# A change to a kernel

A Trainium2 kernel in Tile for eight cores. Each change is traced through the code before it is run; then its result is given, and at the end why.

## The inputs

From the reference program:

~~~python
D_MODEL = 1024
BATCH = 1
SEQ = 1024
DEPTH = 1
MEM_LEN = 256
RET_HEADS = 8
RET_DK = 64
RET_DV = 64
RET_CHUNK = 128
RET_WIDTH = RET_HEADS * RET_DV
RET_THETA_BASE = 10000.0
DIFF_HEADS = 4
DIFF_DQK = 64
DIFF_DV = 2 * DIFF_DQK
DIFF_WIDTH = DIFF_HEADS * DIFF_DV
Q_BLOCK = 128
MIX_WIDTH = RET_WIDTH + DIFF_WIDTH
RET_QK_COLS = RET_HEADS * RET_DK
DIFF_QK_COLS = DIFF_HEADS * 2 * DIFF_DQK
IN_SIZES = (RET_QK_COLS, RET_QK_COLS, RET_WIDTH, RET_WIDTH, DIFF_QK_COLS, DIFF_QK_COLS, DIFF_WIDTH)
IN_COLS = 2 * RET_QK_COLS + 2 * RET_WIDTH + 2 * DIFF_QK_COLS + DIFF_WIDTH
XATTN_HEADS = 4
XATTN_DH = D_MODEL // XATTN_HEADS
FFN_HIDDEN = -(-(8 * D_MODEL) // (3 * 256)) * 256
EPS = 1e-6
kernel_name = "hymba_retention_diffattn_memxattn_swiglu"
_drawn_inputs = setup_float32
def setup_float32(seed: int = 0) -> dict:
    key = jax.random.key(0)
    ks = jax.random.split(key, 24)
    f32 = jnp.float32
    def w(k, shape, fan_in):
        return jax.random.normal(k, shape, f32) * (fan_in ** -0.5)
    def gain(k, shape):
        return 1.0 + 0.02 * jax.random.normal(k, shape, f32)
    L = DEPTH
    return {
        "x": jax.random.normal(ks[0], (BATCH, SEQ, D_MODEL), f32),
        "mem": jax.random.normal(ks[1], (BATCH, MEM_LEN, D_MODEL), f32),
        "norm_mix": gain(ks[2], (L, D_MODEL)),
        "w_in": w(ks[3], (L, D_MODEL, IN_COLS), D_MODEL),
        "diff_q_gain": gain(ks[4], (L, DIFF_DQK)),
        "diff_k_gain": gain(ks[5], (L, DIFF_DQK)),
        "diff_lambda": 0.1 * jax.random.normal(ks[6], (L, 4, DIFF_DQK), f32),
        "diff_subln": gain(ks[7], (L, DIFF_DV)),
        "group_scale": gain(ks[8], (L, MIX_WIDTH)),
        "w_out": w(ks[9], (L, MIX_WIDTH, D_MODEL), MIX_WIDTH),
        "norm_x": gain(ks[10], (L, D_MODEL)),
        "norm_mem": gain(ks[11], (L, D_MODEL)),
        "xq": w(ks[12], (L, D_MODEL, D_MODEL), D_MODEL),
        "xkv": w(ks[13], (L, D_MODEL, 2 * D_MODEL), D_MODEL),
        "xq_gain": gain(ks[14], (L, XATTN_DH)),
        "xk_gain": gain(ks[15], (L, XATTN_DH)),
        "xo": w(ks[16], (L, D_MODEL, D_MODEL), D_MODEL),
        "norm_ffn": gain(ks[17], (L, D_MODEL)),
        "w_gate": w(ks[18], (L, D_MODEL, FFN_HIDDEN), D_MODEL),
        "w_up": w(ks[19], (L, D_MODEL, FFN_HIDDEN), D_MODEL),
        "w_down": w(ks[20], (L, FFN_HIDDEN, D_MODEL), FFN_HIDDEN),
    }
def setup_float32(seed=0):
    import zlib
    import numpy as np
    out = dict(_drawn_inputs(seed))
    spreads = {}
    factors = {'diff_q_gain': 6.183,
     'diff_k_gain': 5.316,
     'diff_subln': 5.216,
     'group_scale': 4.805,
     'norm_x': 8.0,
     'norm_mem': 8.0,
     'xq_gain': 8.0,
     'xk_gain': 8.0,
     'norm_ffn': 13.698}
    for name, (base, spread) in spreads.items():
        noise = np.random.default_rng([zlib.crc32(name.encode()), seed]).standard_normal(out[name].shape)
        drawn = base * np.exp(spread * noise) if base else spread * noise
        out[name] = __import__('jax').numpy.asarray(drawn.astype(out[name].dtype))
    for name, factor in factors.items():
        out[name] = (out[name] * factor).astype(out[name].dtype)
    return out
def setup_inputs():
    return {k: jnp.asarray(v).astype(jnp.bfloat16) for k, v in setup_float32(0).items()}
~~~

## The kernel

This version passes the check below. Parts that the changes do not touch are left out, as marked.

~~~python
import numpy as np
import ml_dtypes
import concourse.bass as bass
import concourse.tile as tile
from concourse import mybir
F32, F32R, F16, BF16 = mybir.dt.float32, mybir.dt.float32r, mybir.dt.float16, mybir.dt.bfloat16
ACTF = mybir.ActivationFunctionType
ALU = mybir.AluOpType
AX = mybir.AxisListType
EPS = 1e-6
ALL = ("core_a", "core_b", "hbm")
def input_shard_spec():
# ... lines 13 to 18 left out
def _tables():
# ... lines 20 to 26 left out
    tab = np.zeros((8, 64, 4, 1024), np.float64)
    for h in range(8):
        lg = np.log1p(-(2.0 ** (-5.0 - h)))
        gq = np.exp(lg * (pos - 512))
        gk = np.exp(-lg * (pos - 512)) * 64 ** -0.5
        tab[h, :, 0], tab[h, :, 1] = c * gq, c * gk
        tab[h, :, 2], tab[h, :, 3] = s * gq, s * gk
    return tab.astype(ml_dtypes.bfloat16)
def _consts():
    i = np.arange(128)
    ident = np.eye(128)
    blk = np.zeros((128, 128))
    for m in range(64):
        blk[(m + 32) % 64, m] = 1.0
    blk[64:, 64:] = 1.0 / 64
    bias = np.where(i[None, :] > i[:, None], -1e30, 0.0)
    m01 = (i[:, None] <= i[None, :]).astype(np.float64)
    return np.stack([ident, blk, bias, m01], 1).astype(ml_dtypes.bfloat16)
def kernel(tc, ins, outs):
    nc = tc.nc
    out = outs[0]
# ... lines 48 to 54 stand in the diff
    V, S, P, GP, SP = nc.vector, nc.scalar, nc.tensor, nc.gpsimd, nc.sync
    pid = SP.partition_id()
    from contextlib import ExitStack
    with ExitStack() as es:
        es.enter_context(tc.manual_schedule())
        pool = es.enter_context(tc.sbuf_pool(name="sb", bufs=1))
        wk = es.enter_context(tc.sbuf_pool(name="wk", bufs=2))
# ... lines 62 to 74 stand in the diff
            w = mm_tile()
            for _ in range(n):
                P.matmul(w[:], lhsT=id_b, rhs=cst[:].rearrange("p a b -> p (a b)"), start=True, stop=True)
        def gate(dst, src):
            GP.tensor_copy(out=dst, in_=src)
        x_own = T([128, 1024], BF16, "x_own")
        SP.dma_start(out=x_own[:], in_=ins["x"][0, :, :])
        gmr = E([8, 128], BF16, "gmr")
        S.dma_start(out=gmr[:], in_=ins["norm_mix"][0, :].rearrange("(a b) -> a b", b=128))
        cst = T([128, 4, 128], BF16, "cst")
# ... lines 85 to 98 stand in the diff
                 (192, 2560, 64, pid * 64), (256, 1024, 64, pid * 64),
                 (320, 3072, 128, (pid // 2) * 128), (448, 1536, 64, pid * 64)]
        def load_win(sel):
# ... lines 102 to 107 stand in the diff
        diff_r = T([128, 8, 128], F16, "diff_r")
        h2T = hT
        a_r1 = T([128, 8, 256], BF16, "a_r1")
        a_r2 = T([128, 8, 96], BF16, "a_r2")
        OC = [(0, 256), (256, 256), (512, 256), (768, 256)]
        ybuf = hT[:].rearrange("p a b c -> p (a b c)").bitcast(BF16)
        y_all = [ybuf[:, 8 * c0:8 * c0 + 8 * n].rearrange("p (r n) -> p r n", n=n) for c0, n in OC]
        shared = [hT, kv_all, ret_r, diff_r, a_r1, a_r2]
        cc = es.enter_context(tc.collective(replica_groups=G, shared_outs=[t[:] for t in shared], sems=20))
        sem_i = iter(cc.sems)
        def bcast(dst, src, **kw):
# ... lines 119 to 126 stand in the diff
            S.activation(out=r[:], in_=ss, func=ACTF.Ln, bias=epsb[:], scale=1.0 / n)
            S.activation(out=r[:], in_=r[:], func=ACTF.Exp, scale=-0.5)
            return r
# ... lines 130 to 140 stand in the diff
        V.scalar_tensor_tensor(out=jx, in0=x_own[:, 512:1024], scalar=1.0, in1=x_own[:, 512:1024], op0=ALU.mult, op1=ALU.mult,
                               accum_out=ssx[:, 1:2])
        sx = T([128, 1], F32, "sx")
        V.tensor_tensor(out=sx[:], in0=ssx[:, 0:1], in1=ssx[:, 1:2], op=ALU.add)
        rx = rstd_of(sx[:], 1024, "rx")
# ... lines 146 to 151 stand in the diff
            for k in range(4):
                P.transpose(tp[:, k, :], xn[:, 512 * hh + 128 * k:512 * hh + 128 * k + 128], id_h[:])
            for k in range(4):
                kk = 4 * hh + k
                if hh == 0:
                    V.tensor_scalar(out=hT_own[:, kk, :], in0=tp[:, k, :], scalar1=gmix[:, kk:kk + 1], scalar2=None, op0=ALU.mult)
                else:
                    S.activation(out=hT_own[:, kk, :], in_=tp[:, k, :], func=ACTF.Copy, scale=gmix[:, kk:kk + 1])
        for k0, k1 in ((0, 2), (4, 6), (2, 4), (6, 8)):
            bcast(hT[:, k0:k1, :, :], hT_own[:, k0:k1, :], repeat="R p k f -> S p k R f")
# ... lines 162 to 178 stand in the diff
        wgu1 = T([128, 8, 2, 256], BF16, "wgu1")
        wgu2 = T([128, 8, 2, 96], BF16, "wgu2")
        def load_w(t, name, j):
            SP.dma_start(out=t[:, 2 * j:2 * j + 2, :], in_=ins[name][0, 256 * j:256 * j + 256, :].rearrange("(k p) c -> p k c", p=128))
        for j in range(4):
            load_w(w_out, "w_out", j)
        for j in range(4):
            load_w(xq, "xq", j)
        id_r = T([128, 128], F32R, "id_r")
# ... lines 188 to 212 stand in the diff
            U = E([128, 512], F32R, "U", bufs=2)
            dr = E([128, 512], F32, "dr", bufs=2)
# ... lines 215 to 253 stand in the diff
        P.transpose(g_ps[:], gr[:, :], cst[0:64, 0, 0:64])
        gains = T([128, 64], F32, "gains")
        V.tensor_copy(out=gains[:], in_=g_ps[:])
        gnx, gnm, gnf, ggrp = (gains[:, 8 * i:8 * i + 8] for i in range(4))
# ... lines 258 to 278 stand in the diff
            if sp is None:
                sp = s_tile()
            for c in range(0, n, 512):
                w = min(512, n - c)
                last = c + w == n
                P.matmul(sp[:, c:c + w], lhsT=QD[:, 128 * i:128 * i + 128], rhs=KT[:, c:c + w], start=True, stop=not last)
                if last:
                    P.matmul(sp[:, n - 128:n], lhsT=id_b, rhs=bias_b, start=False, stop=True)
            nm = E([128, 1], F32, "nm", bufs=3)
            V.tensor_reduce(out=nm[:], in_=sp[:, 0:n], axis=AX.X, op=ALU.max, negate=True)
            pr = E([128, 1024], F16, "pr", bufs=3)
            l = E([128, 1], F32, "l", bufs=4)
            S.activation(out=pr[:, 0:n], in_=sp[:, 0:n], func=ACTF.Exp, bias=nm[:], accum_out=l[:])
            dst_[i] = [pr, l]
        def db(i):
            pr, l = dst_[i]
            pp_ = mm_tile((128, 8, 128), F16)
            for j in range(i + 1):
                P.transpose(pp_[:, j, :], pr[:, 128 * j:128 * j + 128], id_h[:])
            pt = E([128, 8, 128], F16, "pt", bufs=2)
# ... lines 299 to 304 stand in the diff
            ops = mm_tile((128, 128))
            for j in range(i + 1):
                P.matmul(ops[:], lhsT=pt[:, j, :], rhs=vsb[:, j, 64:192], start=(j == 0), stop=(j == i))
            S.activation(out=diff_s[:, i, :], in_=ops[:], func=ACTF.Copy, scale=rl[:])
# ... lines 309 to 327 stand in the diff
                for m in range(n + 1):
                    P.matmul(rp[:, n, :], lhsT=krow[:, m, :], rhs=vsb[:, m, 0:64], start=(m == 0), stop=(m == n))
            S.activation(out=rs[0:64, :, :], in_=rp[0:64, :, :], func=ACTF.Copy)
        def ret_o():
            op_ = mm_tile((128, 8, 64))
            for n in range(8):
                P.matmul(op_[:, n, :], lhsT=stm[:, n, :], rhs=vsb[:, n, 0:64], start=True, stop=(n == 0))
                if n > 0:
                    P.matmul(op_[:, n, :], lhsT=QR[:, 128 * n:128 * n + 128], rhs=rs[:, n - 1, :], start=False, stop=True)
            sq = rgc
            S.activation(out=sq[:], in_=op_[:], func=ACTF.Square)
            o1 = E([128, 8, 64], F32, "o1")
            V.tensor_tensor(out=o1[:], in0=op_[:], in1=sg[:], op=ALU.mult)
            R["o"], R["sq"] = o1, sq
        def ret_fin():
            so = E([128, 8], F32, "so")
            V.tensor_reduce(out=so[:], in_=R["sq"][:], axis=AX.X, op=ALU.add)
            ro = rstd_of(so[:], 64, "ro", 8)
            R["ro"] = ro
        def ret_send():
            V.tensor_tensor(out=ret_s[:], in0=R["o"][:], in1=R["ro"][:].unsqueeze(2).to_broadcast([128, 8, 64]), op=ALU.mult)
            bcast(ret_r[:], ret_s[:], rearrange="R p S f -> S p R f")
        def sigmoid_gate():
            e = rgc
            S.activation(out=e[:], in_=rgc[:], func=ACTF.Exp, scale=-1.0)
            S.activation(out=e[:], in_=e[:], func=ACTF.Ln, bias=1.0)
            S.activation(out=e[:], in_=e[:], func=ACTF.Exp, scale=-1.0)
            GP.tensor_tensor(out=sg[:], in0=e[:], in1=vsb[:, :, 192:256], op=ALU.mult)
# ... lines 356 to 364 left out
        def memory_kv():
# ... lines 366 to 372 left out
            kvp = mm_tile()
            for b in range(2):
                for k in range(8):
                    P.matmul(kvp[:, 256 * b:256 * b + 256], lhsT=mT[:, k, 128 * b:128 * b + 128], rhs=xg[:, k, :], start=(k == 0), stop=(k == 7))
            R["kvp"] = kvp
        def memory_kv2():
            rm, kvp = R["rm"], R["kvp"]
            kvr = L([128, 2, 256], F32, "kvr")
            for b in range(2):
                S.activation(out=kvr[:, b, :], in_=kvp[:, 256 * b:256 * b + 256], func=ACTF.Copy, scale=rm[:, b:b + 1])
            ssk = T([128, 2], F32, "ssk")
            for b in range(2):
                S.activation(out=junk[:, 0:256], in_=kvr[:, b, :], func=ACTF.Square, accum_out=ssk[:, b:b + 1])
            rk_ = rstd_of(ssk[:], 256, "rk_", 2)
            kn = L([128, 2, 256], F16, "kn")
            for b in range(2):
# ... lines 389 to 394 stand in the diff
                    P.transpose(ktp[:, dh, 128 * b:128 * b + 128], kn[:, b, 128 * dh:128 * dh + 128], id_h[:])
            kv_own = T([128, 512], F16, "kv_own")
            V.scalar_tensor_tensor(out=kv_own[:], in0=ktp[:].rearrange("p a b -> p (a b)"), scalar=flag[:, 0:1], in1=vraw[:],
                                   op0=ALU.mult, op1=ALU.add)
# ... lines 399 to 466 stand in the diff
            P.transpose(mp[:, k, :], ret_r[:, 2 * k:2 * k + 2, :].rearrange("p a b -> p (a b)"), id_h[:])
        for k in range(4):
            V.tensor_scalar(out=mixT[:, k, :], in0=mp[:, k, :], scalar1=ggrp[:, k:k + 1], scalar2=None, op0=ALU.mult)
        memory_kv()
        gate(wgu1[0:1, 0, 0, 0:1], diff_r[0:1, 0, 0:1])
        for i, k in enumerate(("w_gate", "w_up")):
            src = ins[k][0, :, :].rearrange("(k p) c -> p k c", p=128)
            SP.dma_start(out=wgu1[:, :, i, :], in_=src[:, :, 0:256])
            SP.dma_start(out=wgu2[:, :, i, :], in_=src[:, :, 256:352])
        early.__exit__(None, None, None)
# ... lines 477 to 495 stand in the diff
            else:
                V.scalar_tensor_tensor(out=jd[:, 1, :], in0=dd[:, h, :], scalar=1.0, in1=dd[:, h, :], op0=ALU.mult, op1=ALU.mult,
                                       accum_out=sd[:, h:h + 1])
        rd = rstd_of(sd[:], 128, "rd", 4)
        for h in range(4):
            V.tensor_scalar(out=dn[:, h, :], in0=dd[:, h, :], scalar1=rd[:, h:h + 1], scalar2=None, op0=ALU.mult)
        mps = [mm_tile((128, 2, 128), F16) for _ in range(2)]
        for h in range(4):
            P.transpose(mps[h // 2][:, h % 2, :], dn[:, h, :], id_h[:])
        for h in range(2):
# ... lines 506 to 539 stand in the diff
            gate(wd1[0:1, 2 * r, 0:1], on)
# ... lines 541 to 552 stand in the diff
            qn = L([128, 256], F16, "qn", bufs=2)
            V.tensor_scalar(out=qn[:], in0=qp[:], scalar1=rq[:], scalar2=None, op0=ALU.mult)
            X["q", h] = qn
        def xT(h):
            qtp = mm_tile((128, 2, 128), F16)
            for d in range(2):
                P.transpose(qtp[:, d, :], X["q", h][:, 128 * d:128 * d + 128], id_h[:])
            qT = L([128, 2, 128], F16, "qT", bufs=2)
            for d in range(2):
                V.tensor_scalar(out=qT[:, d, :], in0=qtp[:, d, :], scalar1=gqk[:, d:d + 1], scalar2=None, op0=ALU.mult)
            X["qT", h] = qT
        def xS(h):
            sp = mm_tile((128, 256))
            for d in range(2):
                P.matmul(sp[:], lhsT=X["qT", h][:, d, :], rhs=kv_all[:, h, 256 * d:256 * d + 256], start=(d == 0), stop=(d == 1))
            nm = L([128, 1], F32, "xnm", bufs=2)
            V.tensor_reduce(out=nm[:], in_=sp[:], axis=AX.X, op=ALU.max, negate=True)
# ... lines 570 to 572 left out
            X["p", h] = pr, l
        def xU(h):
            pr, l = X["p", h]
            rl = L([128, 1], F32, "xrl", bufs=2)
            V.reciprocal(rl[:], l[:])
            pn = L([128, 256], F16, "xpn", bufs=2)
            V.tensor_scalar(out=pn[:], in0=pr[:], scalar1=rl[:], scalar2=None, op0=ALU.mult)
            ptp = mm_tile((128, 2, 128), F16)
            for d in range(2):
                P.transpose(ptp[:, d, :], pn[:, 128 * d:128 * d + 128], id_h[:])
            pT = L([128, 2, 128], F16, "xpT", bufs=2)
            V.tensor_copy(out=pT[:], in_=ptp[:])
            X["pT", h] = pT
        def xV(h):
            otp = mm_tile((128, 2, 128))
            for dv in range(2):
                for kb in range(2):
# ... lines 590 to 627 stand in the diff
        S.preload_act_table(ACTF.Silu)
        for k0, k1 in ((0, 2), (4, 6), (2, 4), (6, 8)):
            bcast(h2T[:, k0:k1, :, :], h2own[:, k0:k1, :], repeat="R p k f -> S p k R f")
        warm(10)
        a1 = L([128, 8, 256], BF16, "a1")
        a2 = L([128, 8, 96], BF16, "a2")
        aT = L([128, 22, 128], BF16, "aT")
        def glu(gp, at, b, n):
            sl = T([128, 256], F32, "sl", p=wk)
            S.activation(out=sl[:, 0:n], in_=gp[:, 0:n], func=ACTF.Silu)
            V.tensor_tensor(out=at[:, b, :], in0=gp[:, n:2 * n], in1=sl[:, 0:n], op=ALU.mult)
        def a_transpose(c0, src, n):
            tpa = mm_tile((128, 8, 128), BF16)
            flat = src[:].rearrange("p a b -> p (a b)")
            for c in range(n):
                o = 128 * (c0 % 16 + c)
                P.transpose(tpa[:, c, :], flat[:, o:o + 128], id_b)
            V.tensor_copy(out=aT[:, c0:c0 + n, :], in_=tpa[:, 0:n, :])
        gps = [mm_tile() for _ in range(4)]
        for ki, k in enumerate(KORD):
            for b in range(4):
                P.matmul(gps[b][:], lhsT=h2T[:, k, b, :], rhs=wgu1[:, k, :, :].rearrange("p a b -> p (a b)"), start=(ki == 0), stop=(ki == 7))
        for b in range(4):
            glu(gps[b][:], a1, b, 256)
        for r in range(6, 8):
            load_wd1(r, a1[0:1, 0, 0:1])
        for r in range(8):
            q0, row, left = 96 * r, 352 * r + 256, 96
            while left:
                c, p0 = q0 // 128, q0 % 128
                n = min(left, 128 - p0)
# ... lines 659 to 665 stand in the diff
        bcast(a_r1[:], a1[:], rearrange="R p S f -> S p R f")
        for b in range(8):
            gp = mm_tile()
            for k in range(8):
                P.matmul(gp[:, 0:192], lhsT=h2T[:, k, b, :], rhs=wgu2[:, k, :, :].rearrange("p a b -> p (a b)"), start=(k == 0), stop=(k == 7))
            glu(gp[:], a2, b, 96)
            if b in (5, 7):
                a_transpose(4 * b - 20, a_r1, 8)
        bcast(a_r2[:], a2[:], rearrange="R p S f -> S p R f")
        ob = out[0, :, :].rearrange("(r p) c -> p r c", p=128)
        for i, (c0, n) in enumerate(OC):
            dp = mm_tile((128, n))
            for k in range(22):
# ... lines 679 to 681 left out
                P.matmul(dp[:], lhsT=aT[:, k, :], rhs=w, start=(k == 0), stop=(k == 21))
# ... lines 683 to 686 left out
~~~

## The check

Each version is built for the chip and then run in the instruction-level simulator with its race detector on. The run must end, and the outputs must be finite and agree with the reference within bounds. A version can fail by a data race, a semaphore race, a deadlock, NaN or inf, wrong values, a read of memory that it has not written, or a refusal by the build. The simulator fills memory that was never written with NaN and refuses most reads of bytes that still belong to an earlier tile. Tile gives a tile its slot at its first write; tiles of one tag take their slots in the order in which the code first writes them, while other ready work may be reordered; a deadlock over slots is found when the kernel is built. The race detector takes semaphore waits and drains, with what follows from them, as order. Queue order serves between TensorE's matmuls and transposes, except in the row-tile case below; on another engine it does not order a compute instruction's write after an earlier compute instruction's read, whatever the distance. It also counts as data races, when nothing orders them, two engines on one PSUM bank and 32-partition quadrant, reads included; two matmuls from different row tiles of one tiling mode into one bank and quadrant; and two Pool instructions in which different Q7 cores both read or both write the same 16 partitions, the cores being counted from each operand's start partition. A wait on an engine's compute instruction covers its earlier compute instructions. Most reads of SBUF or PSUM bytes last written under another tensor's name are refused, padding included.

## Change 1, to the kernel above

~~~diff
--- before.py
+++ after.py
@@ -48,7 +48,9 @@
     G = [list(range(8))]
     t_tab = nc.inline_tensor(_tables(), name="tab_rot")
     t_const = nc.inline_tensor(_consts(), name="tab_const")
-    fl = np.zeros((8, 128, 2), np.float32)
+    fl = np.zeros((8, 128, 4), np.float32)
+    fl[0::2, :, 2] = 1.0
+    fl[1::2, :, 3] = 1.0
     fl[:4, :, 0] = 1.0
     fl[4:, :, 1] = 1.0
     t_flag = nc.inline_tensor(fl, name="tab_flag")
@@ -62,13 +64,15 @@
         early = tc.sbuf_pool(name="early", bufs=1)
         ep = early.__enter__()
         epsum = tc.psum_pool(name="pse", bufs=1)
-        PS = {"p": epsum.__enter__(), "mm": 2, "S": 3}
+        PS = {"p": epsum.__enter__(), "mm": 8, "S": 0}
         def T(shape, dt, name, p=pool, **kw):
             return p.tile(shape, dt, name=name, **kw)
         def E(shape, dt, name, **kw):
             return ep.tile(shape, dt, name=name, **kw)
         def mm_tile(shape=(128, 512), dt=F32):
             return PS["p"].tile(list(shape), dt, name="mm", tag="mm", bufs=PS["mm"])
+        def y_tile():
+            return PS["p"].tile([128, 512], F32, name="yps", tag="y", bufs=2)
         def s_tile(shape=(128, 1024)):
             return PS["p"].tile(list(shape), F32, name="Sps", tag="S", bufs=PS["S"])
         def warm(n):
@@ -85,14 +89,9 @@
         S.dma_start(out=cst[:], in_=t_const[:, :, :])
         S.preload_act_table_set("natural_log_exp_and_others")
         gr = E([64, 128], BF16, "gr")
+        epsb = T([128, 1], F32, "epsb")
+        GP.memset(epsb[:], EPS)
         GP.memset(gr[:], 1.0)
-        GP.dma_start(out=gr[45:46, 64:128], in_=ins["diff_q_gain"][0:1, :])
-        GP.dma_start(out=gr[46:47, 64:128], in_=ins["diff_k_gain"][0:1, :])
-        for i, k in enumerate(["norm_x", "norm_mem", "norm_ffn", "group_scale"]):
-            GP.dma_start(out=gr[8 * i:8 * i + 8, :], in_=ins[k][0, :].rearrange("(a b) -> a b", b=128))
-        GP.dma_start(out=gr[40:41, :], in_=ins["diff_subln"][0:1, :])
-        GP.dma_start(out=gr[41:43, :], in_=ins["xq_gain"][0, :].rearrange("(a b) -> a b", b=128))
-        GP.dma_start(out=gr[43:45, :], in_=ins["xk_gain"][0, :].rearrange("(a b) -> a b", b=128))
         win = E([128, 8, 512], BF16, "win")
         wsrc = ins["w_in"][0, :, :].rearrange("(k p) c -> p k c", p=128)
         wcols = [(0, 0, 64, pid * 64), (64, 2048, 64, pid * 64), (128, 512, 64, pid * 64),
@@ -102,6 +101,13 @@
             for dst, src, n, off in sel:
                 SP.dma_start(out=win[:, :, dst:dst + n], in_=wsrc[:, :, bass.ds(off + src, n)])
         load_win(wcols[:4])
+        SP.dma_start(out=gr[45:46, 64:128], in_=ins["diff_q_gain"][0:1, :])
+        SP.dma_start(out=gr[46:47, 64:128], in_=ins["diff_k_gain"][0:1, :])
+        for i, k in enumerate(["norm_x", "norm_mem", "norm_ffn", "group_scale"]):
+            SP.dma_start(out=gr[8 * i:8 * i + 8, :], in_=ins[k][0, :].rearrange("(a b) -> a b", b=128))
+        SP.dma_start(out=gr[40:41, :], in_=ins["diff_subln"][0:1, :])
+        SP.dma_start(out=gr[41:43, :], in_=ins["xq_gain"][0, :].rearrange("(a b) -> a b", b=128))
+        SP.dma_start(out=gr[43:45, :], in_=ins["xk_gain"][0, :].rearrange("(a b) -> a b", b=128))
         hT = T([128, 8, 8, 128], F16, "hT")
         kv_all = T([128, 8, 512], F16, "kv_all")
         ret_r = T([128, 8, 64], F16, "ret_r")
@@ -119,8 +125,6 @@
             sem = next(sem_i)
             inc = cc.remote_dma_broadcast_einops(dst, src, remote_sem=sem, **kw)
             cc.wait_inc(sem, inc, acquire=[dst])
-        epsb = T([128, 1], F32, "epsb")
-        GP.memset(epsb[:], EPS)
         junk = T([128, 1024], BF16, "junk")
         def rstd_of(ss, n, name, cols=1):
             r = T([128, cols], F32, name, p=wk)
@@ -130,11 +134,6 @@
         id_b, bias_b, m01 = cst[:, 0, :], cst[:, 2, :], cst[:, 3, :]
         id_h = T([128, 128], F16, "id_h")
         V.tensor_copy(out=id_h[:], in_=id_b)
-        warm(6)
-        gm_ps = mm_tile((128, 8), BF16)
-        P.transpose(gm_ps[:], gmr[:], cst[0:8, 0, 0:8])
-        gmix = T([128, 8], F32, "gmix")
-        V.tensor_copy(out=gmix[:], in_=gm_ps[:])
         ssx = T([128, 2], F32, "ssx")
         jx = junk[:, 512:1024]
         S.activation(out=junk[:, 0:512], in_=x_own[:, 0:512], func=ACTF.Square, accum_out=ssx[:, 0:1])
@@ -146,6 +145,11 @@
         xn = E([128, 1024], F16, "xn")
         for hh in range(2):
             V.tensor_scalar(out=xn[:, 512 * hh:512 * hh + 512], in0=x_own[:, 512 * hh:512 * hh + 512], scalar1=rx[:], scalar2=None, op0=ALU.mult)
+        gm_ps = mm_tile((128, 8), BF16)
+        P.transpose(gm_ps[:], gmr[:], cst[0:8, 0, 0:8])
+        warm(3)
+        gmix = T([128, 8], F32, "gmix")
+        V.tensor_copy(out=gmix[:], in_=gm_ps[:])
         hT_own = T([128, 8, 128], F16, "hT_own")
         for hh in range(2):
             tp = mm_tile((128, 4, 128), F16)
@@ -162,17 +166,17 @@
         KORD = (0, 1, 4, 5, 2, 3, 6, 7)
         gate(win[0:1, 0, 256:257], hT_own[0:1, 7, 0:1])
         load_win(wcols[4:])
+        flag = T([128, 4], F32, "flag")
+        SP.dma_start(out=flag[:], in_=t_flag[bass.ds(pid, 1), :, :].rearrange("o p f -> (o p) f"))
+        lamt = T([128, 4, 64], BF16, "lamt")
+        SP.dma_start(out=lamt[:].rearrange("p a b -> p (a b)"),
+                     in_=ins["diff_lambda"][0:1, :, :].rearrange("o a b -> o (a b)").to_broadcast([128, 256]))
         tab = E([64, 4, 1024], BF16, "tab")
         SP.dma_start(out=tab[:], in_=t_tab[bass.ds(pid, 1), :, :, :].rearrange("o p a f -> (o p) a f"))
         mem = E([128, 2, 1024], BF16, "mem")
         SP.dma_start(out=mem[:], in_=ins["mem"][0, :, :].rearrange("(b p) d -> p b d", p=128))
         xkv = E([128, 8, 256], BF16, "xkv")
         SP.dma_start(out=xkv[:], in_=ins["xkv"][0, :, :].rearrange("(k p) c -> p k c", p=128))
-        flag = T([128, 2], F32, "flag")
-        SP.dma_start(out=flag[:], in_=t_flag[bass.ds(pid, 1), :, :].rearrange("o p f -> (o p) f"))
-        lamt = T([128, 4, 64], BF16, "lamt")
-        SP.dma_start(out=lamt[:].rearrange("p a b -> p (a b)"),
-                     in_=ins["diff_lambda"][0:1, :, :].rearrange("o a b -> o (a b)").to_broadcast([128, 256]))
         w_out = T([128, 8, 1024], BF16, "w_out")
         xq = T([128, 8, 1024], BF16, "xq")
         xo = T([128, 8, 1024], BF16, "xo")
@@ -188,25 +192,37 @@
         V.tensor_copy(out=id_r[:], in_=id_b)
         blk_r = E([128, 128], F32R, "blk_r")
         V.tensor_copy(out=blk_r[:], in_=cst[:, 1, :])
-        QR = E([128, 1024], F32R, "QR")
+        QR = E([128, 1024], BF16, "QR")
+        KR = E([128, 1024], BF16, "KR")
         QD = E([128, 1024], F32R, "QD")
         KT = E([128, 1024], F32R, "KT")
-        GP.memset(QR[64:128, :].bitcast(F32), 0.0)
+        GP.memset(QR[64:128, :], 0.0)
+        GP.memset(KR[64:128, :], 0.0)
+        GP.memset(KT[0:64, :].bitcast(F32), 0.0)
         GP.memset(QD[0:64, :].bitcast(F32), 0.0)
         krow = E([128, 8, 128], BF16, "krow")
         GP.memset(krow[:, :, 64:128], 0.0)
-        rs = E([128, 7, 64], F32R, "rs")
-        GP.memset(rs[64:128, :, :].bitcast(F32), 0.0)
+        rs = E([128, 7, 64], BF16, "rs")
+        GP.memset(rs[64:128, :, :], 0.0)
         vsb = E([128, 8, 256], F16, "vsb")
         ret_s = T([128, 8, 64], F16, "ret_s")
         diff_s = T([128, 8, 128], F16, "diff_s")
-        warm(7)
-        qk_ = [s_tile() for t in range(2)]
-        qk = [[qk_[t][:, 512 * hf:512 * hf + 512] for hf in range(2)] for t in range(2)]
+        warm(5)
+        qk = [[mm_tile() for hf in range(2)] for t in range(2)]
         for ki, k in enumerate(KORD):
             for t in range(2):
                 for hf in range(2):
-                    P.matmul(qk[t][hf], lhsT=win[:, k, 128 * t:128 * t + 128], rhs=hT[:, k, 4 * hf:4 * hf + 4, :], start=(ki == 0), stop=(ki == 7))
+                    P.matmul(qk[t][hf][:], lhsT=win[:, k, 128 * t:128 * t + 128], rhs=hT[:, k, 4 * hf:4 * hf + 4, :], start=(ki == 0), stop=(ki == 7))
+        msc = T([128, 1], F32, "msc")
+        def lambda_const():
+            lp = T([128, 2, 64], F32, "lp")
+            ls = T([128, 2], F32, "ls")
+            V.tensor_tensor(out=lp[:], in0=lamt[:, 0:4:2, :], in1=lamt[:, 1:4:2, :], op=ALU.mult)
+            V.tensor_reduce(out=ls[:], in_=lp[:], axis=AX.X, op=ALU.add)
+            S.activation(out=ls[:], in_=ls[:], func=ACTF.Exp)
+            V.tensor_tensor(out=msc[:], in0=ls[:, 1:2], in1=ls[:, 0:1], op=ALU.subtract)
+            V.tensor_scalar(out=msc[:], in0=msc[:], scalar1=-0.2, scalar2=flag[:, 3:4], op0=ALU.add, op1=ALU.mult)
+            V.tensor_tensor(out=msc[:], in0=msc[:], in1=flag[:, 2:3], op=ALU.add)
         Us, Ds, p2s = {}, {}, {}
         def u_evac(t, hf):
             tp_ = qk[t][hf]
@@ -215,39 +231,40 @@
             S.activation(out=U[0:64, :], in_=tp_[0:64, :], func=ACTF.Copy)
             S.activation(out=U[64:128, :], in_=tp_[64:128, :], func=ACTF.Square)
             V.tensor_copy(out=dr[64:128, :], in_=tp_[64:128, :])
-            cs = slice(512 * hf, 512 * hf + 512)
-            dst = QR if t == 0 else KT
-            GP.tensor_tensor(out=dst[0:64, cs], in0=U[0:64, :].bitcast(F32), in1=tab[:, t, cs], op=ALU.mult)
-            Us[t, hf], Ds[t, hf] = U, dr
+            t1 = E([64, 512], F32, "t1", bufs=2)
+            GP.tensor_tensor(out=t1[:], in0=U[0:64, :].bitcast(F32), in1=tab[:, t, 512 * hf:512 * hf + 512], op=ALU.mult)
+            Us[t, hf], Ds[t, hf] = (U, t1), dr
         def u_blk(t, hf):
             p2s[t, hf] = mm_tile()
-            P.matmul(p2s[t, hf][:], lhsT=blk_r[:], rhs=Us[t, hf][:], start=True, stop=True)
+            P.matmul(p2s[t, hf][:], lhsT=blk_r[:], rhs=Us[t, hf][0][:], start=True, stop=True)
         def u_fin(t, hf):
             cs = slice(512 * hf, 512 * hf + 512)
             p2 = p2s[t, hf]
-            U, dr = Us[t, hf], Ds[t, hf]
+            (U, t1), dr = Us[t, hf], Ds[t, hf]
             lnt = E([128, 512], F32, "lnt", bufs=2)
             S.activation(out=lnt[64:128, :], in_=p2[64:128, :], func=ACTF.Ln, bias=epsb[64:128, :])
             S.activation(out=lnt[64:128, :], in_=lnt[64:128, :], func=ACTF.Exp, scale=-0.5)
             u = E([64, 512], F32, "u", bufs=2)
             V.tensor_tensor(out=u[:], in0=p2[0:64, :], in1=tab[:, 2 + t, cs], op=ALU.mult)
-            dst = QR if t == 0 else KT
-            GP.tensor_tensor(out=dst[0:64, cs], in0=dst[0:64, cs].bitcast(F32), in1=u[:], op=ALU.add)
+            dst = QR if t == 0 else KR
+            GP.tensor_tensor(out=dst[0:64, cs], in0=t1[:], in1=u[:], op=ALU.add)
             dst = QD if t == 0 else KT
             gn = gqd if t == 0 else gains[:, 46:47]
             V.scalar_tensor_tensor(out=dst[64:128, cs], in0=dr[64:128, :], scalar=gn[64:128, 0:1], in1=lnt[64:128, :],
                                    op0=ALU.mult, op1=ALU.mult)
-        def v_mm(b2, vp):
-            for b in range(2):
-                for k in range(8):
-                    P.matmul(vp[:, b, :], lhsT=hT[:, k, 2 * b2 + b, :], rhs=win[:, k, 256:512], start=(k == 0), stop=(k == 7))
-        def v_evac(b2, vp, eng):
+        vps = {}
+        def v_mm(b):
+            if b % 2 == 0:
+                vps[b // 2] = mm_tile((128, 2, 256))
+            vp = vps[b // 2]
+            for k in range(8):
+                P.matmul(vp[:, b % 2, :], lhsT=hT[:, k, b, :], rhs=win[:, k, 256:512], start=(k == 0), stop=(k == 7))
+        def v_evac(b2, eng):
             if eng == "S":
-                S.activation(out=vsb[:, 2 * b2:2 * b2 + 2, :], in_=vp, func=ACTF.Copy)
+                S.activation(out=vsb[:, 2 * b2:2 * b2 + 2, :], in_=vps[b2][:], func=ACTF.Copy)
             else:
-                V.tensor_copy(out=vsb[:, 2 * b2:2 * b2 + 2, :], in_=vp)
-        vs = s_tile((128, 2, 2, 256))
-        v_mm(0, vs[:, 0])
+                V.tensor_copy(out=vsb[:, 2 * b2:2 * b2 + 2, :], in_=vps[b2][:])
+        v_mm(0)
         u_evac(0, 0)
         u_evac(1, 0)
         g_ps = mm_tile((128, 64), BF16)
@@ -258,21 +275,31 @@
         gqd = T([128, 1], F32, "gqd")
         V.tensor_scalar(out=gqd[:], in0=gains[:, 45:46], scalar1=0.125, scalar2=None, op0=ALU.mult)
         u_blk(0, 0)
+        v_mm(1)
         u_fin(0, 0)
-        v_mm(1, vs[:, 1])
         u_blk(1, 0)
-        v_evac(0, vs[:, 0], "V")
+        lambda_const()
+        v_mm(2)
+        u_fin(1, 0)
         u_evac(0, 1)
-        u_fin(1, 0)
-        v_evac(1, vs[:, 1], "V")
         u_evac(1, 1)
-        vs2 = s_tile((128, 2, 2, 256))
-        v_mm(2, vs2[:, 0])
+        v_evac(0, "V")
+        v_mm(3)
         u_blk(0, 1)
+        v_mm(4)
         u_fin(0, 1)
-        v_mm(3, vs2[:, 1])
         u_blk(1, 1)
-        v_evac(2, vs2[:, 0], "S")
+        v_mm(5)
+        u_fin(1, 1)
+        v_evac(1, "V")
+        v_mm(6)
+        v_evac(2, "S")
+        v_mm(7)
+        v_evac(3, "S")
+        epsum.__exit__(None, None, None)
+        epsum = tc.psum_pool(name="psd", bufs=1, reuse_waits="tile")
+        PS["p"] = epsum.__enter__()
+        PS["mm"], PS["S"] = 4, 2
         dst_ = {}
         def da(i, sp=None):
             n = 128 * (i + 1)
@@ -299,6 +326,7 @@
             V.tensor_copy(out=pt[:, 0:i + 1, :], in_=pp_[:, 0:i + 1, :])
             rl = E([128, 1], F32, "rl", bufs=3)
             V.reciprocal(rl[:], l[:])
+            V.tensor_tensor(out=rl[:], in0=rl[:], in1=msc[:], op=ALU.mult)
             dst_[i] = [pt, rl]
         def dc(i):
             pt, rl = dst_[i]
@@ -309,19 +337,17 @@
         stm = E([128, 8, 128], F16, "stm")
         R = {}
         def ret_k():
-            kp = mm_tile((128, 8, 64))
+            kp = mm_tile((128, 8, 128), BF16)
             for n in range(8):
-                P.matmul(kp[:, n, :], lhsT=KT[:, 128 * n:128 * n + 128], rhs=id_r[:, 0:64], start=True, stop=True)
-            S.activation(out=krow[:, :, 0:64], in_=kp[:], func=ACTF.Copy)
-        def ret_s_():
-            sps = s_tile()
-            for hf in range(2):
-                sp = sps[:, 512 * hf:512 * hf + 512]
-                for i in range(4):
-                    n = 4 * hf + i
-                    P.matmul(sp[:, 128 * i:128 * i + 128], lhsT=KT[:, 128 * n:128 * n + 128], rhs=QR[:, 128 * n:128 * n + 128], start=True, stop=True)
-                V.tensor_tensor(out=stm[:, 4 * hf:4 * hf + 4, :], in0=sp.rearrange("p (a b) -> p a b", a=4),
-                                in1=m01.unsqueeze(1).to_broadcast([128, 4, 128]), op=ALU.mult)
+                P.transpose(kp[:, n, :], KR[:, 128 * n:128 * n + 128], id_b)
+            S.activation(out=krow[:, :, 0:64], in_=kp[:, :, 0:64], func=ACTF.Copy)
+        def ret_s_(hf):
+            sp = mm_tile()
+            for i in range(4):
+                n = 4 * hf + i
+                P.matmul(sp[:, 128 * i:128 * i + 128], lhsT=KR[:, 128 * n:128 * n + 128], rhs=QR[:, 128 * n:128 * n + 128], start=True, stop=True)
+            V.tensor_tensor(out=stm[:, 4 * hf:4 * hf + 4, :], in0=sp[:].rearrange("p (a b) -> p a b", a=4),
+                            in1=m01.unsqueeze(1).to_broadcast([128, 4, 128]), op=ALU.mult)
         def ret_r_():
             rp = mm_tile((128, 7, 64))
             for n in range(7):
@@ -389,6 +415,9 @@
                 V.tensor_scalar(out=kn[:, b, :], in0=kvr[:, b, :], scalar1=rk_[:, b:b + 1], scalar2=None, op0=ALU.mult)
             vraw = L([128, 512], F16, "vraw")
             GP.tensor_scalar(out=vraw[:], in0=kvr[:].rearrange("p a b -> p (a b)"), scalar1=flag[:, 1:2], scalar2=None, op0=ALU.mult)
+            R["kn"], R["vraw"] = kn, vraw
+        def memory_send():
+            kn, vraw = R["kn"], R["vraw"]
             ktp = mm_tile((128, 2, 256), F16)
             for b in range(2):
                 for dh in range(2):
@@ -399,68 +428,57 @@
             bcast(kv_all[:], kv_own[:], repeat="R p f -> S p R f")
         gqk = T([128, 2], F32, "gqk")
         gdiff = T([128, 4], F32, "gdiff")
-        neglam = T([128, 1], F32, "neglam")
         def small_consts():
             GP.tensor_scalar(out=gqk[:], in0=gains[:, 41:43], scalar1=1.0 / 16, scalar2=None, op0=ALU.mult)
             GP.tensor_tensor(out=gqk[:], in0=gqk[:], in1=gains[:, 43:45], op=ALU.mult)
             GP.tensor_scalar(out=gdiff[:], in0=ggrp[:, 4:8], scalar1=gains[:, 40:41], scalar2=None, op0=ALU.mult)
             GP.tensor_scalar(out=gdiff[:], in0=gdiff[:], scalar1=0.8, scalar2=None, op0=ALU.mult)
-            lp = T([128, 2, 64], F32, "lp")
-            ls = T([128, 2], F32, "ls")
-            V.tensor_tensor(out=lp[:], in0=lamt[:, 0:4:2, :], in1=lamt[:, 1:4:2, :], op=ALU.mult)
-            V.tensor_reduce(out=ls[:], in_=lp[:], axis=AX.X, op=ALU.add)
-            S.activation(out=ls[:], in_=ls[:], func=ACTF.Exp)
-            V.tensor_tensor(out=neglam[:], in0=ls[:, 1:2], in1=ls[:, 0:1], op=ALU.subtract)
-            V.tensor_scalar(out=neglam[:], in0=neglam[:], scalar1=0.2, scalar2=None, op0=ALU.subtract)
-        sp01 = s_tile()
-        da(0, sp01[:, 0:512])
-        da(1, sp01[:, 512:1024])
-        u_fin(1, 1)
-        v_evac(3, vs2[:, 1], "S")
+        da(0, mm_tile())
+        da(1, mm_tile())
         rgc = E([128, 8, 64], F32, "rgc")
         GP.tensor_scalar(out=rgc[:], in0=vsb[:, :, 192:256], scalar1=-80.0, scalar2=None, op0=ALU.max)
         sg = E([128, 8, 64], F32, "sg")
+        da(7)
         db(0)
-        sp23 = s_tile()
-        da(2, sp23[:, 0:512])
-        da(3, sp23[:, 512:1024])
+        da(6)
+        db(1)
         dc(0)
-        sigmoid_gate()
-        db(1)
         ret_k()
         dc(1)
-        ret_s_()
+        db(7)
+        ret_s_(0)
+        dc(7)
+        da(5)
+        db(6)
+        ret_s_(1)
+        dc(6)
+        ret_r_()
+        da(4)
+        db(5)
+        sigmoid_gate()
+        dc(5)
+        for j in range(4):
+            gate(xo[0:1, 2 * j, 0:1], diff_s[0:1, 7, 0:1])
+            load_w(xo, "xo", j)
+        da(2, mm_tile())
+        ret_o()
+        db(4)
+        da(3, mm_tile())
+        dc(4)
+        ret_fin()
         db(2)
-        da(7)
-        dc(2)
+        ret_send()
         db(3)
-        ret_r_()
         memory_xg(0)
         memory_xg(1)
-        da(6)
+        small_consts()
+        dc(2)
         dc(3)
-        ret_o()
-        db(7)
-        da(5)
-        ret_fin()
-        dc(7)
-        db(6)
-        ret_send()
-        da(4)
-        for j in range(4):
-            gate(xo[0:1, 2 * j, 0:1], diff_s[0:1, 2, 0:1])
-            load_w(xo, "xo", j)
-        small_consts()
-        dc(6)
-        db(5)
-        dc(5)
+        bcast(diff_r[:], diff_s[:], rearrange="R p S f -> S p R f")
         memory_stats()
-        db(4)
-        dc(4)
-        bcast(diff_r[:], diff_s[:], rearrange="R p S f -> S p R f")
         epsum.__exit__(None, None, None)
         PS["p"] = es.enter_context(tc.psum_pool(name="psl", bufs=1, reuse_waits="tile"))
-        PS["mm"], PS["S"] = 4, 2
+        PS["mm"], PS["S"] = 6, 0
         mixT = T([128, 8, 128], F16, "mixT")
         mp = mm_tile((128, 4, 128), F16)
         for k in range(4):
@@ -477,19 +495,19 @@
         lp_ = es.enter_context(tc.sbuf_pool(name="late", bufs=1, reuse_waits="tile"))
         def L(shape, dt, name, **kw):
             return lp_.tile(shape, dt, name=name, **kw)
-        yp = s_tile()
+        yp = [y_tile(), y_tile()]
         for c in range(2):
-            P.matmul(yp[:, 512 * c:512 * c + 512], lhsT=id_b, rhs=x_own[:, 512 * c:512 * c + 512], start=True, stop=False)
+            P.matmul(yp[c][:], lhsT=id_b, rhs=x_own[:, 512 * c:512 * c + 512], start=True, stop=False)
         def w_out_half(k0):
             for c in range(2):
                 for k in range(k0, k0 + 4):
-                    P.matmul(yp[:, 512 * c:512 * c + 512], lhsT=mixT[:, k, :], rhs=w_out[:, k, 512 * c:512 * c + 512], start=False, stop=(k == 7))
+                    P.matmul(yp[c][:], lhsT=mixT[:, k, :], rhs=w_out[:, k, 512 * c:512 * c + 512], start=False, stop=(k == 7))
         w_out_half(0)
-        dd = L([128, 4, 128], F32, "dd")
+        dd = L([128, 4, 128], F16, "dd")
         sd = T([128, 4], F32, "sd")
         dn = L([128, 4, 128], F16, "dn")
         jd = L([128, 2, 128], BF16, "jd")
-        V.scalar_tensor_tensor(out=dd[:], in0=diff_r[:, 1:8:2, :], scalar=neglam[:], in1=diff_r[:, 0:8:2, :], op0=ALU.mult, op1=ALU.add)
+        V.tensor_tensor(out=dd[:], in0=diff_r[:, 1:8:2, :], in1=diff_r[:, 0:8:2, :], op=ALU.add)
         for h in range(4):
             if h % 2 == 0:
                 S.activation(out=jd[:, 0, :], in_=dd[:, h, :], func=ACTF.Square, accum_out=sd[:, h:h + 1])
@@ -506,34 +524,34 @@
             V.tensor_scalar(out=mixT[:, 4 + h, :], in0=mps[0][:, h, :], scalar1=gdiff[:, h:h + 1], scalar2=None, op0=ALU.mult)
             S.activation(out=mixT[:, 6 + h, :], in_=mps[1][:, h, :], func=ACTF.Copy, scale=gdiff[:, 2 + h:3 + h])
         w_out_half(4)
+        memory_kv2()
         def add_norm_T(yp, dst_res, gn, dstT, tag):
             ss2 = T([128, 2], F32, "ss2" + tag)
-            V.tensor_copy(out=dst_res[:, 0:512], in_=yp[:, 0:512])
-            S.activation(out=junk[:, 0:512], in_=yp[:, 0:512], func=ACTF.Square, accum_out=ss2[:, 0:1])
+            V.tensor_copy(out=dst_res[:, 0:512], in_=yp[0][:])
+            S.activation(out=junk[:, 0:512], in_=yp[0][:], func=ACTF.Square, accum_out=ss2[:, 0:1])
             s1 = T([128, 1], F32, "s1" + tag)
             GP.tensor_scalar(out=s1[:], in0=ss2[:, 0:1], scalar1=1.0 / 1024, scalar2=EPS, op0=ALU.mult, op1=ALU.add)
-            S.activation(out=junk[:, 512:1024], in_=yp[:, 512:1024], func=ACTF.Square, accum_out=ss2[:, 1:2])
-            V.tensor_copy(out=dst_res[:, 512:1024], in_=yp[:, 512:1024])
+            S.activation(out=junk[:, 512:1024], in_=yp[1][:], func=ACTF.Square, accum_out=ss2[:, 1:2])
+            V.tensor_copy(out=dst_res[:, 512:1024], in_=yp[1][:])
             r = T([128, 1], F32, "r" + tag, p=wk)
             S.activation(out=r[:], in_=ss2[:, 1:2], func=ACTF.Ln, bias=s1[:], scale=1.0 / 1024)
             S.activation(out=r[:], in_=r[:], func=ACTF.Exp, scale=-0.5)
             warm(5)
             dg = T([128, 128], F32R, "dg" + tag)
             V.tensor_scalar(out=dg[:], in0=id_b, scalar1=r[:], scalar2=None, op0=ALU.mult)
+            tqs = []
             for c in range(2):
                 tq = mm_tile()
                 for k in range(4):
                     P.matmul(tq[:, 128 * k:128 * k + 128], lhsT=dst_res[:, 512 * c + 128 * k:512 * c + 128 * k + 128], rhs=dg[:], start=True, stop=True)
-                for k in range(4):
-                    kk = 4 * c + k
-                    if c == 0:
-                        V.tensor_scalar(out=dstT[:, kk, :], in0=tq[:, 128 * k:128 * k + 128], scalar1=gn[:, kk:kk + 1], scalar2=None, op0=ALU.mult)
-                    else:
-                        S.activation(out=dstT[:, kk, :], in_=tq[:, 128 * k:128 * k + 128], func=ACTF.Copy, scale=gn[:, kk:kk + 1])
+                tqs.append(tq)
+            for k in range(4):
+                V.tensor_scalar(out=dstT[:, k, :], in0=tqs[0][:, 128 * k:128 * k + 128], scalar1=gn[:, k:k + 1], scalar2=None, op0=ALU.mult)
+                S.activation(out=dstT[:, 4 + k, :], in_=tqs[1][:, 128 * k:128 * k + 128], func=ACTF.Copy, scale=gn[:, 4 + k:5 + k])
         x1 = L([128, 1024], F32R, "x1")
         x1T = L([128, 8, 128], F16, "x1T")
         add_norm_T(yp, x1, gnx, x1T, "a")
-        memory_kv2()
+        memory_send()
         wd1 = L([128, 16, 1024], BF16, "wd1")
         wd2 = L([128, 6, 1024], BF16, "wd2")
         def load_wd1(r, on):
@@ -541,12 +559,15 @@
             SP.dma_start(out=wd1[:, 2 * r:2 * r + 2, :],
                          in_=ins["w_down"][0, 352 * r:352 * r + 256, :].rearrange("(c p) n -> p c n", p=128))
         oT = L([128, 8, 128], F16, "oT")
-        x2p = s_tile()
+        x2p = [y_tile(), y_tile()]
         X = {}
         def xP(h):
             qp = mm_tile((128, 256))
             for ki, k in enumerate(KORD):
                 P.matmul(qp[:], lhsT=x1T[:, k, :], rhs=xq[:, k, 256 * h:256 * h + 256], start=(ki == 0), stop=(ki == 7))
+            X["qp", h] = qp
+        def xQ(h):
+            qp = X["qp", h]
             sqq = L([128, 1], F32, f"sqq{h}")
             S.activation(out=junk[:, 0:256], in_=qp[:], func=ACTF.Square, accum_out=sqq[:])
             rq = rstd_of(sqq[:], 256, "rq")
@@ -590,38 +611,41 @@
                     P.matmul(otp[:, dv, :], lhsT=kv_all[:, 4 + h, 256 * kb + 128 * dv:256 * kb + 128 * dv + 128], rhs=X["pT", h][:, kb, :],
                              start=(kb == 0), stop=(kb == 1))
             S.activation(out=oT[:, 2 * h:2 * h + 2, :], in_=otp[:], func=ACTF.Copy)
-        def xX(h):
+        def xX(k0, k1):
             for c in range(2):
-                for k in (2 * h, 2 * h + 1):
-                    P.matmul(x2p[:, 512 * c:512 * c + 512], lhsT=oT[:, k, :], rhs=xo[:, k, 512 * c:512 * c + 512], start=False, stop=(k == 7))
+                for k in range(k0, k1):
+                    P.matmul(x2p[c][:], lhsT=oT[:, k, :], rhs=xo[:, k, 512 * c:512 * c + 512], start=False, stop=(k == 7))
         xP(0)
+        xQ(0)
         for r in range(6):
             load_wd1(r, x1T[0:1, 7, 0:1])
         xP(1)
+        xQ(1)
         for c in range(2):
-            P.matmul(x2p[:, 512 * c:512 * c + 512], lhsT=id_r[:], rhs=x1[:, 512 * c:512 * c + 512], start=True, stop=False)
+            P.matmul(x2p[c][:], lhsT=id_r[:], rhs=x1[:, 512 * c:512 * c + 512], start=True, stop=False)
         xT(0)
         xP(2)
         xS(0)
         xT(1)
+        xQ(2)
         xP(3)
+        xU(0)
         xS(1)
-        xU(0)
+        xQ(3)
+        xV(0)
         xT(2)
-        xV(0)
+        xX(0, 2)
         xS(2)
         xU(1)
         xT(3)
         xV(1)
-        xX(0)
         xS(3)
+        xX(2, 4)
         xU(2)
+        xU(3)
         xV(2)
-        xX(1)
-        xU(3)
         xV(3)
-        xX(2)
-        xX(3)
+        xX(4, 8)
         x2 = L([128, 1024], F32R, "x2")
         h2own = L([128, 8, 128], F16, "h2own")
         add_norm_T(x2p, x2, gnf, h2own, "b")
@@ -659,7 +683,7 @@
                 SP.dma_start(out=wd2[p0:p0 + n, c, :], in_=ins["w_down"][0, row:row + n, :])
                 q0, row, left = q0 + n, row + n, left - n
         for b in range(4, 8):
-            gp = s_tile((128, 512))
+            gp = mm_tile()
             for k in range(8):
                 P.matmul(gp[:], lhsT=h2T[:, k, b, :], rhs=wgu1[:, k, :, :].rearrange("p a b -> p (a b)"), start=(k == 0), stop=(k == 7))
             glu(gp[:], a1, b, 256)
~~~

### Trace

1. Hunks in order.
   - `fl`/`flag` widen to 4 columns.
   - First PSUM pool becomes mm 8, S 0, and `y_tile` is added (tag "y", 2 slots).
   - `epsb` moves up, and the `gr` DMAs move from Pool to SP.
   - `gm_ps` and its warm-up move after `xn`.
   - `flag`/`lamt` loads move up.
   - `QR`, `rs` become BF16, with a new BF16 `KR`; `KT[0:64]` is zeroed.
   - `qk` becomes four mm tiles, and `lambda_const`/`msc` and `t1` are new.
   - The v/u sequence is reordered, with a new pool "psd" (mm 4, S 2).
   - `ret_k` uses transposes, and `ret_s_` takes a half.
   - `memory_kv2` is split, and the attention order is new.
   - "psl" gets mm 6 plus y 2.
   - `dd` becomes F16, `yp`/`x2p` become lists, `xP` splits into `xP`/`xQ`, `xX` takes a range, and the late `gp` uses mm.

2. PSUM space. "pse": 8 banks of mm. "psd": `s_tile` is 1024 fp32 = 4096 B = 2 banks, so 2·2 + 4 = 8. "psl": 6 + 2 = 8. `epsum` is rebound to "psd", so the later `epsum.__exit__` closes that one. The reads of "pse" tiles are issued before its exit, the last being `v_evac(3, "S")`, and "psd" opens with `reuse_waits="tile"`. Every printed `s_tile` call under S 0 has been replaced. The opening lines of `memory_kv` are left out, so its first PSUM tile cannot be seen.

3. `flag` and lambda. Even core: columns 2, 3 = 1, 0, so `msc` = (…)·0 + 1 = 1. Odd core: (e1 − e0 − 0.2)·1 + 0, the old `neglam`. `db` multiplies `rl` by `msc`, so odd cores send the scaled half; `dd` = odd + even equals the old `neglam`·odd + even. `lambda_const()` is called before the first `db`, and both its loads are issued earlier. `memory_kv2` still uses column 1, and column 0 is now used in `memory_send`. Values agree.

4. Does `gr` get its bytes before the transpose? `GP.memset(gr[:], 1.0)` precedes the SP DMAs in code and Tile tracks the overlap, so each DMA waits. The DMAs are BF16 to BF16, so no cast forbids SP. `epsb` is now set earlier than every `rstd_of`. Closed.

5. `t1`, `U`, `dr` have two slots: the third user, `u_evac(0, 1)`, follows `u_fin(0, 0)` and the fourth follows `u_fin(1, 0)`. No cycle.

6. Does a later `start=True` in a vps bank harm the first half? `v_mm(0)` completes its sum before `v_mm(1)` starts; the Trainium skill's PSUM page says `first_mm` clears bits over the bank, not data. The first half stands, and `v_evac` reads after both.

7. Retention operands. `KR[64:128]`, `QR[64:128]`, `rs[64:128]` are memset to zero, and rows 0:64 come from `u_fin` or the copy of `rp`. `KR` rows 0:64 = `t1` + `u`, the old sum in one write. `KT[0:64]` is zero and `QD[0:64]` too, so `da` is unchanged. `ret_k` transposes BF16 `KR` into BF16 `kp`: 8·128·2 = 2048 B, one bank, dtype unchanged as a transpose requires, unit step and even runs; only columns 0:64 are copied. `QR` × `rs` are both BF16.

8. Is BF16 enough? For head 0 the decay factor reaches about e^16, well inside BF16 range; rounding is about 0.2–0.4% per element, and `krow` and the tables already were BF16. The masked part is finite fp32 times 0. The bounds are not printed, so a small risk remains.

9. Pool cores. The new memsets start at 64 (`KR`, `QR`, `rs`) or 0 (`KT`). Later Pool writes into `KR`/`QR` go to rows 0:64, other bytes; `KT[64:128]` and `rs[0:64]` are written by Vector and Scalar. `t1` and `U[0:64]` start at 0 on both sides, so the same core meets the same partitions.

10. Slots in "psd". `pr` (3): da 0, 1, 7, then da6 needs `db(0)`, da5 `db(1)`, da4 `db(7)`, da2 `db(6)`, da3 `db(5)`; each precedes it. `pt` (2): db7 needs `dc(0)`, db6 `dc(1)`, db5 `dc(7)`, db4 `dc(6)`, db2 `dc(5)`, db3 `dc(4)`; each precedes it. mm (4): da0, da1, db0, db1, then dc0 takes da0's, ret_k da1's, dc1 db0's, db7 db1's, ret_s_(0) dc0's, all read earlier. S: da7, da6, da5 after da7's exponent. `da(3, mm_tile())` spans 512 fp32 = one bank.

11. `sigmoid_gate` writes `sg` before `ret_o`, which then overwrites `rgc`: an access Tile tracks. `stm`, `krow`, `rs` are all written before `ret_o`. The `xo` gate reads `diff_s[0:1, 7, 0:1]`, written by `dc(7)` earlier; that work needs no later Pool instruction. All eight `dc` precede the `diff_r` broadcast.

12. Late part. Of the printed tiles, mm (6) goes to mp, kvp, mps0, mps1, warm, tq0, tq1 and ktp; mp, mps0, mps1 and kvp (by `memory_kv2`) are all read out before `add_norm_T`. `kn` and `vraw` pass through `R`. Cross attention, in brackets a tile that is read out by then: qp0, qp1, qtp0, qp2, sp0, qtp1, qp3 (qp0, `xQ(0)`), ptp0 (qp1, `xQ(1)`), sp1 (qtp0), otp0 (qp2, `xQ(2)` earlier), qtp2 (sp0), sp2 (qtp1), ptp1 (qp3, `xQ(3)` earlier). `qn`: xQ2 after `xT(0)`, xQ3 after `xT(1)`. `xpT`: xU2 after `xV(0)`, xU3 after `xV(1)`. `xX(0, 2)`, `(2, 4)`, `(4, 8)` follow the `xV` calls that write those `oT` rows; together k = 0..7, with stop at 7.

13. `x2p` takes the two y slots after `add_norm_T` has read `yp`; each tile is its own bank. Vector and Scalar both read `yp[0]`, one tensor, which Tile serialises per bank. In `add_norm_T` Vector reads `tqs[0]` and Scalar `tqs[1]`, different banks.

14. SBUF. Early grows by `KR` 2048 + `t1` 4096 − `QR` 2048 − `rs` 896 = 3200 B; the hidden memory tiles prevent a total. The printed tiles leave some room, but not a great deal.

15. Weighing. No fault was found. The riskiest new access is the sharing of mm slots in "psd", closed by `db(i)`/`dc(i)` standing before each reuse; BF16 rounding, SBUF space and the unseen tile of `memory_kv` are the residual doubts. The forecast is a pass.

Verdict before the run: it passes the check (chance of passing: 79 in 100).

### Result

The version passed the check.

## Why change 1 passed

A near version deadlocked:

~~~text
concourse.bass_interp.DeadlockException: Deadlock detected!
Core 0, ins I-430, BassTilePoolBoundary (release boundary of pool pse) from kernel.py::297 deadlocked waiting for instruction I-446, InstActivation from kernel.py::264 to complete in instruction I-430
Core 0, ins I-430, BassTilePoolBoundary (release boundary of pool pse) from kernel.py::297 deadlocked waiting for instruction I-447, InstActivation from kernel.py::264 to complete in instruction I-430
Core 0, ins I-430, BassTilePoolBoundary (release boundary of pool pse) from kernel.py::297 deadlocked waiting for instruction I-1628, BassTileRelease from test.py::544 to start in instruction I-430
[cut]
~~~

From that version to this one:

~~~diff
--- before.py
+++ after.py
@@ -294,5 +294,7 @@
         v_evac(1, "V")
         v_mm(6)
+        v_evac(2, "S")
         v_mm(7)
+        v_evac(3, "S")
         epsum.__exit__(None, None, None)
         epsum = tc.psum_pool(name="psd", bufs=1, reuse_waits="tile")
@@ -324,5 +326,6 @@
             V.tensor_copy(out=pt[:, 0:i + 1, :], in_=pp_[:, 0:i + 1, :])
             rl = E([128, 1], F32, "rl", bufs=3)
-            V.tensor_tensor(out=rl[:], in0=msc[:], in1=l[:], op=ALU.divide)
+            V.reciprocal(rl[:], l[:])
+            V.tensor_tensor(out=rl[:], in0=rl[:], in1=msc[:], op=ALU.mult)
             dst_[i] = [pt, rl]
         def dc(i):
@@ -432,6 +435,4 @@
             GP.tensor_scalar(out=gdiff[:], in0=gdiff[:], scalar1=0.8, scalar2=None, op0=ALU.mult)
         da(0, mm_tile())
-        v_evac(2, "S")
-        v_evac(3, "S")
         da(1, mm_tile())
         rgc = E([128, 8, 64], F32, "rgc")
~~~

The place most easily broken is the boundary between PSUM pools. The change closes "pse" with `epsum.__exit__` and opens "psd", so under the manual schedule no last reader of a "pse" tile may stand behind an instruction of its engine that needs a "psd" tile; a reader issued before the exit does not. The last readers are `v_evac(2, "S")` and `v_evac(3, "S")`, which read `vps[2]` and `vps[3]`, filled by `v_mm(4)` to `v_mm(7)`. Here both calls stand above the exit, beside `v_mm(7)`.

The near version put them after `da(0, mm_tile())`, below the exit. Its message names I-430, "release boundary of pool pse", waiting for the activations I-446 and I-447. Counted from the hunk heads, line 264 is the `S.activation` in `v_evac` and line 297 of the near version is `epsum.__exit__`, so the two are the copies of `v_evac(2, "S")` and `v_evac(3, "S")`, the only calls that take that branch. The other differing lines, in `db`, touch no "pse" tile. The part of the message that is shown does not print the other side of the circle. Likely `da(0)` comes first on ScalarE, and its `S.activation(out=pr...)` reads a "psd" tile that cannot exist before the boundary. The kernel enters `tc.manual_schedule()`, under which ScalarE issues its instructions in the order written, so the copies would sit behind it. The rule that a pool's release waits for readers of its tiles comes from the message.

The other "pse" readers, up to `u_fin(1, 1)` and `v_evac(1, "V")`, also precede the exit.

The trace in hindsight. The forecast was right. Step 2 decided it: it states that the reads of "pse" tiles are issued before its exit, "the last being `v_evac(3, "S")`". Step 15 then puts the main risk elsewhere, on mm slot sharing in "psd", and the trace never says that a late reader could deadlock the boundary. Recounted, the orders of first writes in steps 5 and 10, that of the printed tiles in step 12 and the 3200 B of step 14 hold. Step 14's "leave some room" is a guess with no sum; step 12's mm order leaves out any PSUM tile that the left-out start of `memory_kv` takes. The result settles SBUF space, the BF16 rounding of step 8 and that unseen tile for this check. On a chip: not run.

To carry over. When a change closes one PSUM pool and opens another in the same banks, check that each last reader of the old pool's tiles is issued before the exit, and not behind an instruction of the same engine that needs the new pool.
